# Two-layer hybrid block: windowed attention, bidirectional gated linear attention, spatial gating

A Trainium2 kernel in Tile, and a series of changes to it. Each change is traced through the code, then its result is given.

The kernel runs `L` = 2 layers over 512 tokens of width 1024, each mixing three branches under sigmoid gates and adding the result to the residual. Weights stream over the sync queue into `wr` tiles, ScalarE and VectorE split them into `F32R` high and low parts, and TensorE forms three products per block into `pm` tiles. Query and key rotation, `attention`, `gla`, `ln_v` and `spatial` are Python generators in `sides`. Each `advance` adds credit, and `step` draws from the first `WIDTH` = 2 generators; within an `advance`, a `yield None` parks a generator until the next call. Recorded accesses order readers and writers and decide when a tile's slot is released, and `pin` also keeps chosen instructions in program order.

## The inputs

The reference program's inputs, by name, type and shape:

~~~text
x: float32 [1, 512, 1024]
w_in: float32 [2, 1024, 8448]
norm_gain: float32 [2, 1024]
lb_logits: float32 [2, 1024]
hg_norm_gain: float32 [2, 4, 128]
sg_ln_gain: float32 [2, 512]
sg_ln_bias: float32 [2, 512]
w_spatial: float32 [2, 4, 128, 128]
b_spatial: float32 [2, 4, 128]
q_norm_gain: float32 [2, 64]
k_norm_gain: float32 [2, 64]
sink_logits: float32 [2, 8]
w_branch_a: float32 [2, 512, 1024]
w_branch_b: float32 [2, 512, 1024]
w_branch_c: float32 [2, 512, 1024]
w_out: float32 [2, 1024, 1024]
~~~

## The kernel

This version passes the check below.

~~~python
import numpy as np
import concourse.bass as bass
from concourse import mybir
from concourse.masks import make_identity
F32 = mybir.dt.float32
F32R = mybir.dt.float32r
I32 = mybir.dt.int32
AF = mybir.ActivationFunctionType
ALU = mybir.AluOpType
AX = mybir.AxisListType.X
PSUM = bass.MemoryType.PSUM
P = 128
D = 1024
T = 512
L = 2
NT = T // P
KT = D // P
H = 4
EPS = 1e-6
NEG = -3.0e38
GC1 = 0.044715
GC2 = 2.0 * 0.7978845608028654
C_QA, C_FF, C_FB, C_IA, C_ZA = 0, 512, 1024, 1536, 2048
C_UB, C_VB, C_ZB = 2560, 3072, 3584
C_QC, C_KV, C_ZC = 4096, 4608, 4864
C_GA, C_GB, C_GC = 5376, 6400, 7424
R_LNG, R_LNB, R_BS, R_GQ, R_GQS, R_GK, R_GKS, R_SINK, R_LEN = 0, 512, 1024, 1536, 1600, 1664, 1728, 1792, 1800
V_LB, V_HG, V_LEN = 0, 16, 24
def weight_plan():
    plan = []
    def nat(c):
        plan.append(("n", c, 0))
        plan.append(("n", c, 1))
    for c in (C_QC, C_QC + 256):
        nat(c)
    for g in range(2):
        plan.append(("z", g))
    nat(C_KV)
    for g in range(2, 4):
        plan.append(("z", g))
    for c in (C_IA, C_IA + 256):
        nat(c)
    for h in range(H):
        for c in (C_QA, C_FF, C_FB, C_ZA):
            plan.append(("t", c + P * h))
    for br, cg in ((2, C_GC), (0, C_GA), (1, C_GB)):
        if br == 0:
            nat(C_VB)
            nat(C_VB + 256)
            for g in range(4):
                plan.append(("t", C_UB + P * g))
                plan.append(("t", C_ZB + P * g))
        for j in range(KT):
            plan.append(("t", cg + P * j))
            if j % 2 == 0:
                plan.append(("b", br, j))
    for u in range(4):
        plan.append(("o", u, 0))
        plan.append(("o", u, 1))
    return plan
PLAN = weight_plan()
NW = len(PLAN)
def pack_weights(w_in, wa, wb, wc, wo):
    out = np.empty((L * NW, P, 1024), w_in.dtype)
    for l in range(L):
        wi = w_in[l].reshape(KT, P, -1)
        wcp = wc[l].reshape(2, 4, 64, D).transpose(1, 0, 2, 3)
        br = [w.reshape(4, P, D) for w in (wa[l], wb[l], wcp)]
        w2 = wo[l].reshape(KT, P, D)
        for i, it in enumerate(PLAN):
            if it[0] == "t":
                blk = wi[:, :, it[1] : it[1] + P]
            elif it[0] == "z":
                g = C_ZC + it[1] * 64
                blk = np.concatenate([wi[:, :, g : g + 64], wi[:, :, g + 256 : g + 320]], axis=2)
            elif it[0] == "n":
                blk = wi[4 * it[2] : 4 * it[2] + 4, :, it[1] : it[1] + 256]
            elif it[0] == "b":
                w = br[it[1]]
                j = it[2]
                blk = np.concatenate([w[:, :, j * P : (j + 1) * P], w[:, :, (j + 1) * P : (j + 2) * P]], axis=0)
            else:
                blk = w2[4 * it[2] : 4 * it[2] + 4, :, it[1] * 256 : it[1] * 256 + 256]
            out[l * NW + i] = blk.transpose(1, 0, 2).reshape(P, 1024)
    return out
def custom(tile, off, dims):
    a = tile[:]
    return bass.AP(a.tensor, a.offset + off, [list(a.ap[0])] + [list(d) for d in dims])
def hybrid_kernel(tc, x, wpk, brow, gainb, pvec, wsp, trig, amask, imask, out):
    nc = tc.nc
    from contextlib import ExitStack
    with ExitStack() as es:
        cp = es.enter_context(tc.tile_pool(name="const", bufs=1))
        wp = es.enter_context(tc.tile_pool(name="wts", bufs=4))
        sb = es.enter_context(tc.tile_pool(name="work", bufs=2))
        pp = es.enter_context(tc.tile_pool(name="psum", bufs=3, space=PSUM))
        dp = es.enter_context(tc.tile_pool(name="spill", bufs=1, space=bass.MemoryType.DRAM))
        build(nc, tc, cp, wp, sb, pp, dp, x, wpk, brow, gainb, pvec, wsp, trig, amask, imask, out)
N_RAW, N_HI, N_LO = 4, 4, 4
N_M4, N_T2, N_PM, N_PS = 19, 8, 3, 5
def build(nc, tc, cp, wp, sb, pp, dp, x, wpk, brow, gainb, pvec, wsp, trig, amask, imask, out):
    V, S, G, E = nc.vector, nc.scalar, nc.gpsimd, nc.tensor
    cnt = [0]
    def nm(s):
        cnt[0] += 1
        return f"{s}_{cnt[0]}"
    def m4(shape=(P, 1024), dt=F32):
        return sb.tile(list(shape), dt, name=nm("m4"), tag="m4", bufs=N_M4)
    def t2(shape=(P, 512), dt=F32):
        return sb.tile(list(shape), dt, name=nm("t2"), tag="t2", bufs=N_T2)
    def small(n):
        return sb.tile([P, n], F32, name=nm("sm"), tag="small", bufs=24)
    def ps_main(shape=(P, 512)):
        return pp.tile(list(shape), F32, name=nm("pm"), tag="pm", bufs=N_PM)
    def ps_side(shape=(P, 512), dt=F32):
        return pp.tile(list(shape), dt, name=nm("ps"), tag="ps", bufs=N_PS)
    wstate = {"loaded": 0, "conv": 0}
    raws, his, los = {}, {}, {}
    def w_load_to(i):
        while wstate["loaded"] < min(i, L * NW):
            k = wstate["loaded"]
            t = wp.tile([P, 1024], F32, name=nm("wr"), tag="wr", bufs=N_RAW)
            pin(nc.sync.dma_start(t, wpk[k]))
            raws[k] = t
            wstate["loaded"] += 1
    def w_conv_to(i, order=None):
        while wstate["conv"] < min(i, L * NW):
            k = wstate["conv"]
            w_load_to(k + 1)
            r = raws.pop(k)
            hi = wp.tile([P, 1024], F32R, name=nm("wh"), tag="wh", bufs=N_HI)
            lo = wp.tile([P, 1024], F32R, name=nm("wl"), tag="wl", bufs=N_LO)
            split(r, hi, lo, order)
            his[k], los[k] = hi, lo
            wstate["conv"] += 1
    def split(src, hi_dst, lo_dst, order=None):
        a = S.copy(hi_dst, src)
        b = V.tensor_tensor(lo_dst, src, hi_dst.bitcast(F32), ALU.subtract)
        if order is not None:
            order(a)
            order(b)
    pin = tc.keep_in_program_order
    wi = [0]
    def w_next():
        i = wi[0]
        wi[0] += 1
        w_conv_to(i + 1)
        return his[i], los[i]
    def w_ahead(n):
        w_conv_to(wi[0] + n)
        w_load_to(wi[0] + n + N_RAW)
    def x_tile(src, tb):
        t = m4()
        pin(nc.sync.dma_start(t, src[tb * P : (tb + 1) * P, :]))
        return t
    def load_gain(l):
        t = m4()
        pin(nc.sync.dma_start(t, gainb[l].partition_broadcast(P)))
        return t
    xt = [x_tile(x, 0)]
    w_load_to(1)
    gain = load_gain(0)
    w_load_to(2)
    xt += [x_tile(x, tb) for tb in range(1, NT)]
    x1 = dp.tile([T, D], F32, name="x1")
    touch = small(1)
    V.memset(touch, 0.0)
    S.activation(touch, touch, AF.Sigmoid)
    ident = cp.tile([P, P], F32, name="ident")
    make_identity(nc, ident)
    identr = cp.tile([P, P], F32R, name="identr")
    V.tensor_copy(identr, ident)
    warm = ps_side()
    for _ in range(32):
        E.matmul(warm[:, :P], ident, ident, start=True, stop=True)
    def rstd(ss, n, scale, eng, order=lambda ins: None):
        v, y, a = small(n), small(n), small(n)
        order(eng.tensor_scalar(v, ss, scale, EPS, ALU.mult, ALU.add))
        order(eng.tensor_scalar(y.bitcast(I32), v.bitcast(I32), -0.5, float(0x5F3759DF), ALU.mult, ALU.add))
        order(eng.tensor_scalar_mul(v, v, -0.5))
        for _ in range(3):
            order(eng.tensor_tensor(a, y, y, ALU.mult))
            order(eng.tensor_tensor(a, a, v, ALU.mult))
            order(eng.scalar_tensor_tensor(y, a, 1.5, y, ALU.add, ALU.mult))
        return y
    def rope_row(l):
        rr = cp.tile([P, R_LEN - R_GQ], F32, name=nm("rr"), tag="rr", bufs=1)
        pin(nc.sync.dma_start(rr, brow[l, R_GQ:].partition_broadcast(P)))
        return rr
    def rope_tables(rr, order=lambda ins: None):
        tabs = cp.tile([P, 4, NT, 64], F32, name=nm("tabs"), tag="tabs", bufs=1)
        for i, sc in enumerate((0.125, 0.125, 1.0, 1.0)):
            gb = rr[:, 64 * i : 64 * i + 64].unsqueeze(1).broadcast_to((P, NT, 64))
            order(V.scalar_tensor_tensor(tabs[:, i], trg[:, i % 2], sc, gb, ALU.mult, ALU.mult))
        return tabs
    def gate_consts(l, eng):
        br = cp.tile([P, R_GQ], F32, name=nm("br"), tag="br", bufs=1)
        eng.dma_start(br, brow[l, :R_GQ].partition_broadcast(P))
        ws = cp.tile([P, 4, P], F32, name=nm("ws"), tag="ws", bufs=1)
        eng.dma_start(ws, wsp[l])
        return br, ws
    class Prelude:
        def __init__(self, gain):
            self.gain = gain
            self.xs = {}
            self.r = {}
            self.hth = sb.tile([P, KT, T], F32R, name=nm("hth"), tag="hth", bufs=1)
            self.htl = sb.tile([P, KT, T], F32R, name=nm("htl"), tag="htl", bufs=1)
        def stats(self, tbs, eng, order=None, order2=lambda ins: None):
            n = len(tbs)
            ss = small(n)
            for i, tb in enumerate(tbs):
                self.xs[tb] = m4()
                a = S.activation(self.xs[tb], xt[tb], AF.Square, accum_out=ss[:, i : i + 1])
                if order is not None:
                    order(a)
            r = rstd(ss, n, 1.0 / D, eng, order2)
            for i, tb in enumerate(tbs):
                self.r[tb] = r[:, i : i + 1]
        def scale(self, tbs, order=lambda ins: None):
            for tb in tbs:
                order(V.scalar_tensor_tensor(self.xs[tb], xt[tb], self.r[tb], self.gain, ALU.mult, ALU.mult))
        def turn(self, tb, order=None):
            for half in range(2):
                pt = ps_side((P, 4, P))
                for k in range(4):
                    kk = half * 4 + k
                    E.transpose(pt[:, k, :], self.xs[tb][:, kk * P : (kk + 1) * P], ident)
                ks, ts = slice(4 * half, 4 * half + 4), slice(tb * P, (tb + 1) * P)
                split(pt, self.hth[:, ks, ts], self.htl[:, ks, ts], order)
    pre = Prelude(gain)
    pre.stats([0], V, pin)
    w_conv_to(1, pin)
    pre.scale([0])
    w_conv_to(2, pin)
    pre.stats([1], V, pin)
    pre.turn(0, pin)
    pre.scale([1])
    w_conv_to(3, pin)
    pre.turn(1, pin)
    w_conv_to(4, pin)
    pre.stats([2, 3], V, pin)
    trg = cp.tile([P, 2, NT, 64], F32, name="trg")
    pin(nc.sync.dma_start(trg, trig))
    rr = rope_row(0)
    w_load_to(N_RAW)
    am = cp.tile([P, 3 * P], F32, name="am")
    nc.sync.dma_start(am, amask)
    im = cp.tile([P, 5, 32], I32, name="im")
    nc.sync.dma_start(im, imask)
    pvc = cp.tile([P, V_LEN], F32, name="pvc")
    nc.sync.dma_start(pvc, pvec)
    lb = cp.tile([P, L, 8], F32, name="lb")
    oml = cp.tile([P, L, 8], F32, name="oml")
    def lower_bounds():
        lg = pvc[:, V_LB : V_LB + 16].rearrange("p (l c) -> p l c", l=L)
        mx = small(8)
        V.tensor_tensor(mx, lg[:, 0, :], lg[:, 1, :], ALU.max)
        ex = cp.tile([P, L, 8], F32, name="ex")
        for l in range(L):
            V.tensor_tensor(ex[:, l, :], lg[:, l, :], mx, ALU.subtract)
        S.activation(ex, ex, AF.Exp)
        den = small(8)
        V.tensor_tensor(den, ex[:, 0, :], ex[:, 1, :], ALU.add)
        rden = small(8)
        V.reciprocal(rden, den)
        for l in range(L):
            V.tensor_tensor(ex[:, l, :], ex[:, l, :], rden, ALU.mult)
        V.tensor_tensor(lb[:, 0, :], ex[:, 0, :], ex[:, 0, :], ALU.subtract)
        cs = small(8)
        V.tensor_tensor(cs, ex[:, 0, :], ex[:, 1, :], ALU.add)
        V.tensor_tensor(lb[:, 1, :], cs, ex[:, 0, :], ALU.subtract)
        V.tensor_scalar_max(lb, lb, 0.0)
        V.tensor_scalar(oml, lb, -1.0, 1.0, ALU.mult, ALU.add)
    def nat_pair(units, hth, htl, pair, mid=None):
        po = ps_main((P, 2, 256))
        for k in range(2):
            if k == 1 and mid is not None:
                mid()
            tb = 2 * pair + k
            n = 0
            for kt in range(8):
                wh, wl = units[kt // 4]
                o = (kt % 4) * 256
                lh = hth(kt, tb)
                ll = htl(kt, tb)
                for a, b in ((lh, wh), (ll, wh), (lh, wl)):
                    E.matmul(po[:, k, :], a, b[:, o : o + 256], start=n == 0, stop=n == 23)
                    n += 1
        return po
    def t_block(wh, wl, o, mvh, mvl, nk, mid=None):
        po = ps_main()
        n = 0
        for kt in range(nk):
            if kt == nk // 2 and mid is not None:
                mid()
            a = wh[:, o + kt * P : o + (kt + 1) * P]
            b = wl[:, o + kt * P : o + (kt + 1) * P]
            for s, m in ((a, mvh(kt)), (a, mvl(kt)), (b, mvh(kt))):
                E.matmul(po, s, m, start=n == 0, stop=n == 3 * nk - 1)
                n += 1
        return po
    sides = []
    credit = [0.0]
    turn = [0]
    WIDTH = 2
    def step(waiting):
        act = [g for g in sides[:WIDTH] if g not in waiting]
        if not act:
            return None
        turn[0] += 1
        g = act[turn[0] % len(act)]
        try:
            c = next(g)
        except StopIteration:
            sides.remove(g)
            return 0.0
        if c is None:
            waiting.append(g)
            return 0.0
        return c
    def advance(us):
        credit[0] += us
        waiting = []
        while sides and credit[0] > 0:
            c = step(waiting)
            if c is None:
                break
            credit[0] -= c
        credit[0] = min(credit[0], 2.0 * us if sides else 0.0)
    def flush(upto=()):
        while sides and (not upto or any(u in sides for u in upto)):
            step([])
        credit[0] = min(credit[0], 0.0)
    tabs = []
    for l in range(L):
        more = l + 1 < L
        hth, htl = pre.hth, pre.htl
        hg = pvc[:, V_HG + 4 * l : V_HG + 4 * l + 4]
        def hnat(t):
            return lambda kt, tb: t[:, kt, tb * P : (tb + 1) * P]
        def htok(t):
            return lambda kt: t[:, kt, :]
        hN = (hnat(hth), hnat(htl))
        hT = (htok(hth), htok(htl))
        def yget(ts):
            return lambda kt: ts[kt // 2][:, kt % 2, :]
        def ytiles():
            return [m4((P, 2, T), F32R) for _ in range(2)], [m4((P, 2, T), F32R) for _ in range(2)]
        def between(us, extra):
            if extra is not None:
                extra()
            advance(us)
        def nat_units(handlers, us, mids=()):
            n = len(handlers)
            u = []
            for pair in range(2):
                for i in range(n):
                    if pair == 0:
                        u.append((w_next(), w_next()))
                    extra = mids[i] if pair == 0 and i < len(mids) else None
                    po = nat_pair(u[i], *hN, pair, lambda: between(us, extra))
                    if pair == 1:
                        w_ahead(i + 1)
                    handlers[i](pair, po)
                    advance(us)
        def main_t():
            po = t_block(*w_next(), 0, *hT, KT, lambda: advance(2.6))
            w_ahead(1)
            return po
        qt = [None] * NT
        ktt = []
        vC = t2((P, NT, P))
        def norm_rope(src, nh, it, pair):
            w = 2 * nh * 64
            s4 = src.rearrange("p b (h d) -> p b h d", d=64)
            sq, a, b = t2(), t2(), t2()
            S.activation(sq[:, :w].rearrange("p (b n) -> p b n", b=2), src, AF.Square)
            a4 = a[:, :w].rearrange("p (b h d) -> p b h d", b=2, d=64)
            b4 = b[:, :w].rearrange("p (b h d) -> p b h d", b=2, d=64)
            tC = tabs[0][:, it, 2 * pair : 2 * pair + 2, :].unsqueeze(2).broadcast_to((P, 2, nh, 64))
            tS = tabs[0][:, it + 1, 2 * pair : 2 * pair + 2, :].unsqueeze(2).broadcast_to((P, 2, nh, 64))
            V.tensor_tensor(a4, s4, tC, ALU.mult)
            V.tensor_tensor(b4[:, :, :, 0:32], s4[:, :, :, 32:64], tS[:, :, :, 0:32], ALU.mult)
            V.tensor_tensor(b4[:, :, :, 32:64], s4[:, :, :, 0:32], tS[:, :, :, 32:64], ALU.mult)
            ss = small(2 * nh)
            V.tensor_reduce(ss, sq[:, :w].rearrange("p (h d) -> p h d", d=64), AX, ALU.add)
            V.tensor_tensor(a[:, :w], a[:, :w], b[:, :w], ALU.add)
            r = rstd(ss, 2 * nh, 1.0 / 64, V)
            return a[:, :w].rearrange("p (h d) -> p h d", d=64), r.unsqueeze(2).broadcast_to((P, 2 * nh, 64))
        def rope_q(u, pair, po):
            q8, r = norm_rope(po, 4, 0, pair)
            yield 3.0
            yield None
            V.tensor_tensor(q8, q8, r, ALU.mult)
            qn = m4((P, 8, P), F32R)
            split(q8, qn[:, :, 0:64], qn[:, :, 64:128])
            yield None
            yield None
            yield None
            yield None
            yield None
            yield None
            for k in range(2):
                tb = 2 * pair + k
                if qt[tb] is None:
                    qt[tb] = m4((P, 8, P), F32R)
                pt = ps_side((P, 4, P), F32R)
                for i in range(4):
                    E.transpose(pt[:, i, :], qn[:, 4 * k + i, :], identr)
                S.copy(qt[tb][:, 4 * u : 4 * u + 4, :], pt.bitcast(F32))
            yield 0.5
        def rope_k(pair, po):
            S.copy(vC[:, 2 * pair : 2 * pair + 2, :], po[:, :, 128:256])
            k4, r = norm_rope(po[:, :, 0:128], 2, 2, pair)
            yield 1.5
            yield None
            V.tensor_tensor(k4, k4, r, ALU.mult)
            k8 = k4.unsqueeze(2).broadcast_to((P, 4, 2, 64))
            kn = m4((P, 2, 4, 2, 64), F32R)
            split(k8, kn[:, 0], kn[:, 1])
            yield None
            yield None
            if not ktt:
                ktt.extend((m4((P, 2, T), F32R), m4((P, 2, T), F32R)))
            for hl in range(2):
                pt = ps_side((P, 4, P), F32R)
                for i in range(4):
                    E.transpose(pt[:, i, :], kn[:, hl, i].rearrange("p a d -> p (a d)"), identr)
                dst = ktt[hl][:, :, 2 * pair * P : 2 * (pair + 1) * P].rearrange("p h (b t) -> p b h t", b=2)
                S.copy(dst, pt.bitcast(F32).rearrange("p (b h) t -> p b h t", b=2))
            yield 0.5
        def begin(g):
            next(g)
            sides.append(g)
        def do_q(u):
            return lambda pair, po: begin(rope_q(u, pair, po))
        def do_kv(pair, po):
            begin(rope_k(pair, po))
        def attention(qb):
            k0, k1 = max(qb - 1, 0), min(qb + 2, NT)
            nkb = k1 - k0
            nk = nkb * P
            off = (k0 - qb + 1) * P
            rc, dn, mxs, m, esk = small(8), small(8), small(8), small(8), small(8)
            sms = []
            for h in range(8):
                g = h // 4
                if h % 2 == 0:
                    sm2 = m4((P, 2, nk))
                sms.append(sm2[:, h % 2, :])
                sp = ps_side()
                E.matmul(sp[:, :nk], qt[qb][:, h, :], ktt[0][:, g, k0 * P : k1 * P], start=True, stop=False)
                E.matmul(sp[:, :nk], qt[qb][:, h, :], ktt[1][:, g, k0 * P : k1 * P], start=False, stop=True)
                V.tensor_tensor_reduce(
                    sms[h], sp[:, :nk], am[:, off : off + nk], 1.0, NEG, ALU.add, ALU.max, mxs[:, h : h + 1]
                )
                yield 0.5
                if h == 3:
                    yield None
            V.tensor_tensor(m, mxs, sink, ALU.max)
            V.tensor_tensor(esk, sink, m, ALU.subtract)
            V.tensor_scalar_mul(m, m, -1.0)
            for h in range(8):
                S.activation(sms[h], sms[h], AF.Exp, bias=m[:, h : h + 1], accum_out=dn[:, h : h + 1])
            S.activation(esk, esk, AF.Exp)
            V.tensor_tensor(dn, dn, esk, ALU.add)
            V.reciprocal(rc, dn)
            yield 0.5
            yield None
            for h in range(8):
                V.tensor_scalar_mul(sms[h], sms[h], rc[:, h : h + 1])
            yield 2.0
            yield None
            yield None
            po = ps_side((P, 4, P))
            pes = {}
            for kb in range(nkb + 1):
                if kb < nkb:
                    for g in range(2):
                        pt = ps_side((P, 4, P))
                        for i in range(4):
                            E.transpose(pt[:, i, :], sms[4 * g + i][:, kb * P : (kb + 1) * P], ident)
                        pes[kb, g] = t2((P, 4, P))
                        S.copy(pes[kb, g], pt)
                if kb > 0:
                    for g in range(2):
                        E.matmul(
                            po[64 * g : 64 * g + 64],
                            vC[:, k0 + kb - 1, 64 * g : 64 * g + 64],
                            pes[kb - 1, g],
                            start=kb == 1,
                            stop=kb == nkb,
                            tile_position=(0, 64 * g),
                        )
                yield 0.0
                yield None
            o = t2((P, 4, P))
            qs = slice(qb * P, (qb + 1) * P)
            for i in range(2):
                V.tensor_tensor(o[:, 2 * i : 2 * i + 2], po[:, 2 * i : 2 * i + 2], szc[i][:, :, qs], ALU.mult)
                split(o[:, 2 * i : 2 * i + 2], yCh[i][:, :, qs], yCl[i][:, :, qs])
            yield 1.5
        def rest_of_prelude():
            for tb in (2, 3):
                pre.turn(tb)
        def second_half():
            pre.scale([2, 3], pin)
            if not tabs:
                tabs.append(rope_tables(rr, pin))
        sink = rr[:, R_SINK - R_GQ : R_SINK - R_GQ + 8]
        nat_units([do_q(0), do_q(1)], 2.6, (second_half, rest_of_prelude))
        szc = [m4((P, 2, T)) for _ in range(2)]
        for g in range(4):
            if g == 2:
                nat_units([do_kv], 2.6)
                if l == 0:
                    lower_bounds()
            po = main_t()
            sg = t2()
            S.activation(sg, po, AF.Sigmoid)
            V.tensor_tensor(szc[g // 2][:, g % 2, :], po, sg, ALU.mult)
            advance(2.6)
        flush()
        yCh, yCl = ytiles()
        att = [attention(qb) for qb in range(NT)]
        sides.extend(att)
        vA = [m4((P, 2, 512)) for _ in range(2)]
        def do_ia(u):
            def f(pair, po):
                S.copy(vA[pair][:, :, u * 256 : (u + 1) * 256], po)
            return f
        nat_units([do_ia(0), do_ia(1)], 2.6)
        yAh, yAl = ytiles()
        br, ws = gate_consts(l, nc.sync)
        def gates(po, d, h, ff, kd):
            sf, sk = t2(), t2()
            S.activation(sf, po, AF.Sigmoid)
            S.activation(sk, po, AF.Sigmoid, scale=-1.0)
            c = 4 * d + h
            o, b = oml[:, l, c : c + 1], lb[:, l, c : c + 1]
            V.tensor_scalar(ff[:, 1 - d, :], sf, o, b, ALU.mult, ALU.add)
            V.tensor_scalar_mul(kd[:, d, :], sk, o)
        def gla(h, q, ff, kd, sz):
            ksum = t2()
            V.tensor_tensor(ksum, kd[:, 0, :], kd[:, 1, :], ALU.add)
            qd = m4((P, 2, T))
            V.tensor_tensor(qd, ff, q.unsqueeze(1).broadcast_to((P, 2, T)), ALU.mult)
            cb = ps_side((P, 4, 4, 32))
            pc = sb.tile([P, 4, 32], F32, name=nm("pc"), tag="pc", bufs=2)
            pm = m4((P, 4, 256))
            def q_op(t0, m):
                if m < 32:
                    return custom(qd, t0, ([2 * m, 16 // m], [T + m, 2], [1, m]))
                return qd[:, (t0 // m) & 1, t0 : t0 + min(m, P)]
            def k_mix(m):
                kx = t2()
                S.copy(
                    kx.rearrange("p (g b m) -> p g b m", b=2, m=m), custom(kd, 0, ([2 * m, nb // 2], [T + m, 2], [1, m]))
                )
                return kx
            def k_op(t0, m):
                return kd[:, (t0 // m) & 1, t0 : t0 + min(m, P)]
            def compact(slot, kk, qq):
                for j in range(16):
                    p0 = 32 * (j % 4)
                    E.matmul(
                        cb[p0 : p0 + 32, slot, j // 4, :], kk(32 * j), qq(32 * j),
                        start=True, stop=True, tile_position=(0, p0),
                    )
            def diag_dst(off, n):
                return custom(pm, off, ([512, 2], [384, 2], [1, n]))
            m, lvl, nb = 1, 0, T
            kx = k_mix(m)
            yield 1.5
            yield None
            compact(0, lambda t: ksum[:, t : t + 32], lambda t: q[:, t : t + 32])
            V.tensor_copy(pc, cb[:, 0])
            while m < 256:
                if m <= 8:
                    slot = (lvl + 1) % 4
                    compact(slot, lambda t: kx[:, t : t + 32], lambda t: q_op(t, m))
                    V.copy_predicated(pc, im[:, lvl, :].unsqueeze(1).broadcast_to((P, 4, 32)), cb[:, slot])
                elif m <= 32:
                    if m == 16:
                        dg = ps_side((P, 4, P))
                    for j in range(16):
                        jq = j if m == 16 else j ^ 1
                        p0, f0 = 32 * (j % 4), 32 * (jq % 4)
                        E.matmul(
                            dg[p0 : p0 + 32, j // 4, f0 : f0 + 32],
                            kx[:, 32 * j : 32 * j + 32] if m == 16 else k_op(32 * j, m),
                            q_op(32 * jq, m),
                            start=True, stop=True, tile_position=(0, p0),
                        )
                elif m == 64:
                    for j in range(8):
                        p0, f0 = 64 * (j % 2), 64 * ((j ^ 1) % 2)
                        E.matmul(
                            dg[p0 : p0 + 64, j // 2, f0 : f0 + 64], k_op(64 * j, m), q_op(64 * (j ^ 1), m),
                            start=True, stop=True, tile_position=(0, p0),
                        )
                    S.copy(diag_dst(0, P), dg.rearrange("p (a b) t -> p a b t", a=2))
                    for qu in range(4):
                        pr = slice(32 * qu, 32 * qu + 32)
                        V.copy_predicated(
                            diag_dst(32 * qu, 32)[pr],
                            im[pr, 4, :].unsqueeze(1).unsqueeze(1).broadcast_to((32, 2, 2, 32)),
                            pc[pr].rearrange("p (a b) t -> p a b t", a=2),
                        )
                else:
                    l128 = ps_side((P, 4, P))
                    for c in range(4):
                        E.matmul(l128[:, c, :], k_op(P * c, m), q_op(P * (c ^ 1), m), start=True, stop=True)
                    S.copy(
                        custom(pm, 128, ([512, 2], [128, 2], [1, P])), l128.rearrange("p (a b) t -> p a b t", a=2)
                    )
                ng = nb // 2
                fv = ff.rearrange("p s (g b) -> p s g b", b=2)
                for side in range(2):
                    for t, d in ((qd, side), (kd, 1 - side)):
                        v = t[:, side, :].rearrange("p (g b m) -> p g b m", b=2, m=m)[:, :, side, :]
                        f = fv[:, d, :, 1 - side]
                        V.tensor_tensor(v, v, f.unsqueeze(2).broadcast_to((P, ng, m)), ALU.mult)
                if m < 128:
                    ffn = sb.tile([P, 2, ng], F32, name=nm("f2"), tag=f"f2_{h % 2}_{lvl % 2}", bufs=1)
                    V.tensor_tensor(ffn, fv[:, :, :, 0], fv[:, :, :, 1], ALU.mult)
                    ff = ffn
                m *= 2
                nb //= 2
                lvl += 1
                if m <= 16:
                    kx = k_mix(m)
                yield 1.8
                yield None
            kt = ps_side((P, 4, P))
            for c in range(4):
                E.transpose(kt[:, c, :], k_op(P * c, m), ident)
            kts = t2((P, 4, P))
            S.copy(kts, kt)
            yield None
            st = ps_side((P, 2, P))
            for hf in range(2):
                for c in range(2):
                    E.matmul(
                        st[:, hf, :], kts[:, 2 * hf + c, :], vA[hf][:, c, h * P : (h + 1) * P], start=c == 0, stop=c == 1
                    )
            sts = t2((P, 2, P))
            S.copy(sts, st)
            yield None
            po = ps_side((P, 4, P))
            for t in range(4):
                hf = t // 2
                for c in range(2):
                    E.matmul(
                        po[:, t, :],
                        pm[:, 2 * hf + c, (t % 2) * P : (t % 2 + 1) * P],
                        vA[hf][:, c, h * P : (h + 1) * P],
                        start=c == 0,
                        stop=False,
                    )
                E.matmul(po[:, t, :], q_op(P * t, m), sts[:, 1 - hf, :], start=False, stop=True)
            y = t2((P, 4, P))
            S.activation(y, po, AF.Square)
            ss = small(4)
            V.tensor_reduce(ss, y, AX, ALU.add)
            r = rstd(ss, 4, 1.0 / P, V)
            yield 0.7
            yield None
            yield None
            V.tensor_tensor(y, po, r.unsqueeze(2).broadcast_to((P, 4, P)), ALU.mult)
            yield 0.7
            yield None
            pt = ps_side()
            for t in range(4):
                E.transpose(pt[:, t * P : (t + 1) * P], y[:, t, :], ident)
            yf = t2()
            V.tensor_tensor(yf, pt, sz, ALU.mult)
            split(yf, yAh[h // 2][:, h % 2, :], yAl[h // 2][:, h % 2, :])
            yield 1.5
        glas = []
        for h in range(H):
            po = main_t()
            q = sb.tile([P, T], F32, name=nm("q"), tag="q", bufs=2)
            S.copy(q, po)
            advance(2.6)
            ff, kd = m4((P, 2, T)), m4((P, 2, T))
            for d in range(2):
                po = main_t()
                gates(po, d, h, ff, kd)
                advance(2.6)
            po = main_t()
            sz = sb.tile([P, T], F32, name=nm("sz"), tag="sz", bufs=2)
            S.activation(sz, po, AF.Sigmoid)
            V.scalar_tensor_tensor(sz, po, hg[:, h : h + 1], sz, ALU.mult, ALU.mult)
            g = gla(h, q, ff, kd, sz)
            glas.append(g)
            sides.append(g)
            advance(2.6)
        acc = []
        def merge(yh, yl, fn):
            pend = None
            for j in range(KT):
                po = main_t()
                sg = t2()
                S.activation(sg, po, AF.Sigmoid)
                if j % 2 == 0:
                    pend = w_next()
                advance(2.6)
                po = t_block(*pend, (j % 2) * 512, yget(yh), yget(yl), 4)
                w_ahead(1)
                fn(j, po, sg)
                advance(2.6)
        def acc_c(j, po, sg):
            if j % 2 == 0:
                acc.append(m4((P, 2, T)))
            V.tensor_tensor(acc[j // 2][:, j % 2, :], po, sg, ALU.mult)
        def acc_a(j, po, sg):
            V.tensor_tensor(sg, po, sg, ALU.mult)
            a = acc[j // 2][:, j % 2, :]
            V.tensor_tensor(a, a, sg, ALU.add)
        flush(att)
        merge(yCh, yCl, acc_c)
        vg = [m4((P, 2, 512)) for _ in range(2)]
        uz = []
        yBh, yBl = ytiles()
        def gelu(po, dst, tmp):
            S.activation(tmp, po, AF.Square)
            V.tensor_scalar(tmp, tmp, GC1, 1.0, ALU.mult, ALU.add)
            V.tensor_tensor(tmp, po, tmp, ALU.mult)
            S.activation(tmp, tmp, AF.Sigmoid, scale=GC2)
            V.tensor_tensor(dst, po, tmp, ALU.mult)
        def do_vb(u):
            def f(pair, po):
                tmp = t2((P, 2, 256))
                gelu(po, vg[pair][:, :, u * 256 : (u + 1) * 256], tmp)
            return f
        nat_units([do_vb(0), do_vb(1)], 2.6)
        def ln_v():
            mv = small(8)
            mv2 = mv.rearrange("p (n c) -> p n c", c=2)
            for n in range(NT):
                st = small(6)
                V.bn_stats(st, vg[n // 2][:, n % 2, :])
                V.bn_aggr(mv2[:, n, :], st)
            r = rstd(mv2[:, :, 1], NT, 1.0, V)
            yield 2.5
            yield None
            for n in range(NT):
                v = vg[n // 2][:, n % 2, :]
                V.tensor_scalar(v, v, mv2[:, n, 0:1], r[:, n : n + 1], ALU.subtract, ALU.mult)
                V.tensor_tensor(v, v, br[:, R_LNG : R_LNG + 512], ALU.mult)
                V.tensor_tensor(v, v, br[:, R_LNB : R_LNB + 512], ALU.add)
                yield 1.5
        def spatial(g):
            po = ps_side((P, 4, P))
            for n in range(NT):
                E.matmul(po[:, n, :], vg[n // 2][:, n % 2, g * P : (g + 1) * P], ws[:, g, :], start=True, stop=True)
            y = t2((P, 4, P))
            bs = br[:, R_BS + g * P : R_BS + (g + 1) * P].unsqueeze(1).broadcast_to((P, 4, P))
            V.tensor_tensor(y, po, bs, ALU.add)
            yf = y.rearrange("p n t -> p (n t)")
            u = uz[g // 2][:, g % 2, :]
            V.tensor_tensor(yf, yf, u, ALU.mult)
            split(yf, yBh[g // 2][:, g % 2, :], yBl[g // 2][:, g % 2, :])
            yield 2.0
        lnv = ln_v()
        sides.append(lnv)
        if more:
            rr = rope_row(l + 1)
            tabs[0] = rope_tables(rr)
        spat = []
        for g in range(4):
            if g % 2 == 0:
                uz.append(m4((P, 2, T)))
            po = main_t()
            u = uz[g // 2][:, g % 2, :]
            tmp = t2()
            gelu(po, u, tmp)
            advance(2.6)
            po = main_t()
            tmp = t2()
            S.activation(tmp, po, AF.Sigmoid)
            V.tensor_tensor(tmp, po, tmp, ALU.mult)
            V.tensor_tensor(u, u, tmp, ALU.mult)
            advance(2.6)
        flush([lnv] + glas)
        for g in range(4):
            sides.append(spatial(g))
        merge(yAh, yAl, acc_a)
        flush()
        mgh, mgl = [], []
        def acc_b(j, po, sg):
            if j % 2 == 0:
                mgh.append(m4((P, 2, T), F32R))
                mgl.append(m4((P, 2, T), F32R))
            V.tensor_tensor(sg, po, sg, ALU.mult)
            a = acc[j // 2][:, j % 2, :]
            V.tensor_tensor(a, a, sg, ALU.add)
            split(a, mgh[j // 2][:, j % 2, :], mgl[j // 2][:, j % 2, :])
        merge(yBh, yBl, acc_b)
        def mnat(ts):
            return lambda kt, tb: ts[kt // 2][:, kt % 2, tb * P : (tb + 1) * P]
        xt = [x_tile(x if l == 0 else x1, tb) for tb in range(NT)]
        if more:
            pre = Prelude(load_gain(l + 1))
        mN = (mnat(mgh), mnat(mgl))
        def out_pair(un, u, pair, mid=None):
            po = nat_pair(un, *mN, pair, mid)
            for k in range(2):
                tb = 2 * pair + k
                xv = xt[tb][:, u * 256 : (u + 1) * 256]
                pin(V.tensor_tensor(xv, xv, po[:, k, :], ALU.add))
                if not more:
                    S.dma_start(out[tb * P : (tb + 1) * P, u * 256 : (u + 1) * 256], xv)
                elif u == 3:
                    S.dma_start(x1[tb * P : (tb + 1) * P, :], xt[tb])
            if more and u == 3:
                pre.stats([2 * pair, 2 * pair + 1], V, None, pin)
        for u in range(2):
            un = (w_next(), w_next())
            out_pair(un, u, 0)
            out_pair(un, u, 1)
            w_ahead(2)
        un = [(w_next(), w_next()) for _ in range(2)]
        out_pair(un[0], 2, 0)
        out_pair(un[1], 3, 0)
        out_pair(un[0], 2, 1, (lambda: pre.scale([0, 1], pin)) if more else None)
        w_ahead(1)
        def first_turns():
            pre.turn(0)
            pre.turn(1)
        out_pair(un[1], 3, 1, first_turns if more else None)
        w_ahead(2)
def host_arrays(inputs):
    a = {k: np.asarray(v) for k, v in inputs.items()}
    ct = np.ascontiguousarray
    f = a["x"].dtype
    arrays = {}
    arrays["x"] = ct(a["x"].reshape(T, D))
    arrays["wpk"] = pack_weights(a["w_in"], a["w_branch_a"], a["w_branch_b"], a["w_branch_c"], a["w_out"])
    def swap(g):
        return np.concatenate([g[:, 32:], g[:, :32]], axis=1)
    qg, kg = a["q_norm_gain"], a["k_norm_gain"]
    arrays["brow"] = ct(
        np.concatenate(
            [
                a["sg_ln_gain"],
                a["sg_ln_bias"],
                a["b_spatial"].reshape(L, 512),
                qg,
                swap(qg),
                kg,
                swap(kg),
                a["sink_logits"],
            ],
            axis=1,
        )
    )
    arrays["gainb"] = ct(a["norm_gain"])
    lbl = a["lb_logits"].reshape(L, 8, P).transpose(2, 0, 1).reshape(P, 16)
    hgt = a["hg_norm_gain"].transpose(2, 0, 1).reshape(P, 8)
    arrays["pvec"] = ct(np.concatenate([lbl, hgt], axis=1))
    arrays["wsp"] = ct(a["w_spatial"].transpose(0, 3, 1, 2))
    half = 32
    inv = (10000.0 ** (-np.arange(half, dtype=np.float64) / half)).astype(np.float32)
    ang = np.arange(T, dtype=np.float32)[:, None] * inv[None, :]
    c = np.cos(ang.astype(np.float64)).astype(np.float32)
    s = np.sin(ang.astype(np.float64)).astype(np.float32)
    cc = np.concatenate([c, c], axis=1).reshape(NT, P, 64).transpose(1, 0, 2)
    sn = np.concatenate([-s, s], axis=1).reshape(NT, P, 64).transpose(1, 0, 2)
    arrays["trig"] = ct(np.stack([cc, sn], axis=1))
    qi, ki = np.arange(P)[:, None], np.arange(P)[None, :]
    arrays["amask"] = ct(
        np.concatenate(
            [np.where(ki >= qi, 0.0, NEG), np.zeros((P, P)), np.where(ki <= qi, 0.0, NEG)], axis=1
        ).astype(np.float32)
    )
    si, ti = (np.arange(P) % 32)[:, None], np.arange(32)[None, :]
    xr = si ^ ti
    masks = [(xr >= m) & (xr < 2 * m) for m in (1, 2, 4, 8)] + [xr < 16]
    arrays["imask"] = ct(np.stack(masks, axis=1).astype(np.int32))
    assert arrays["x"].dtype == f
    return arrays
NAMES = ["x", "wpk", "brow", "gainb", "pvec", "wsp", "trig", "amask", "imask"]
def kernel(**inputs):
    import concourse.bacc as bacc
    import concourse.tile as tile
    from concourse.bass_utils import run_bass_kernel_spmd
    arrays = host_arrays(inputs)
    nc = bacc.Bacc("TRN2", target_bir_lowering=False, num_devices=1)
    args = [
        nc.dram_tensor(f"in_{n}", arrays[n].shape, mybir.dt.from_np(arrays[n].dtype), kind="ExternalInput").ap()
        for n in NAMES
    ]
    out = nc.dram_tensor("out_0_dram", (T, D), F32, kind="ExternalOutput").ap()
    with tile.TileContext(nc) as tc:
        hybrid_kernel(tc, *args, out)
    r = run_bass_kernel_spmd(nc, [{f"in_{n}": arrays[n] for n in NAMES}], core_ids=[0])
    return r.results[0]["out_0_dram"].reshape(1, T, D)
~~~

## The check

Each version is built for the chip and then run in the instruction-level simulator with its race detector on. The run must end, and the outputs must be finite and agree with the reference within bounds. A version can fail by a data race (a PSUM bank conflict among them), a semaphore race, a deadlock, NaN or inf, wrong values, a read of memory that it has not written, or a refusal by the build. The simulator fills memory that was never written with NaN and refuses most reads of bytes that still belong to an earlier tile. Tile gives a tile its slot at its first write; tiles of one tag take their slots in the order in which the code first writes them, while other ready work may be reordered; a deadlock over slots is found when the kernel is built.

## Change 1, to the kernel above

~~~diff
--- before.py
+++ after.py
@@ -623,7 +623,7 @@
                         f = fv[:, d, :, 1 - side]
                         V.tensor_tensor(v, v, f.unsqueeze(2).broadcast_to((P, ng, m)), ALU.mult)
                 if m < 128:
-                    ffn = sb.tile([P, 2, ng], F32, name=nm("f2"), tag=f"f2_{h % 2}_{lvl % 2}", bufs=1)
+                    ffn = sb.tile([P, 2, ng], F32, name=nm("f2"), tag="f2", bufs=2)
                     V.tensor_tensor(ffn, fv[:, :, :, 0], fv[:, :, :, 1], ALU.mult)
                     ff = ffn
                 m *= 2
~~~

The change puts every `ffn` tile of every head under the single tag `f2` with two buffers, where each head parity and level parity had its own one-buffer tag. Two things are to be checked: whether two `gla` generators interleaved by `step` can always give the next `ffn` a slot while its source `ff` is still held, and whether each `ffn` is kept until its last reader.

Each `gla` writes seven `ffn` tiles, at `m` = 1 to 64. A tile is last read one level later, by the four multiplies that use `f` and, below `m` = 128, by the `V.tensor_tensor(ffn, ...)` that writes the next tile. One generator holds one slot between levels and needs two at each write after its first.

`step` draws from `sides[:WIDTH]`. Following `credit` in layer 0, head 0 traces `m` = 1, 2, 4, 8 in the fourth to seventh `advance` calls of head 1, and `sides.append(g)` then adds head 1. The eighth call traces head 0's `m` = 16. In head 2's first call `turn` is 153, so `act[1]`, head 1, writes its `m` = 1 tile; head 0's `m` = 32 write follows.

At that write head 0's `m` = 16 tile and head 1's `m` = 1 tile fill both slots. The first is freed only after the waiting multiply has read it. The second is freed only after head 1's `m` = 2 write, which code order puts behind the waiting one. Retention holds, since no slot leaves a tile with a pending reader, and that closes the circle.

Verdict: it deadlocks.

Result: the version deadlocked.

~~~text
DeadlockException: Deadlock detected!
Tile br_1047_6853 (needed by I-6854, InstDMACopy from kernel.py::198) is waiting for a slot of tag 'br' of pool 'const' (bufs=1); all of that tag's slots are held by br_233_1409.
Tile ws_1048_6855 (needed by I-6856, InstDMACopy from kernel.py::200) is waiting for a slot of tag 'ws' of pool 'const' (bufs=1); all of that tag's slots are held by ws_234_1411.
Tile f2_377_2214 (needed by I-2215, InstTensorTensor from kernel.py::627) is waiting for a slot of tag 'f2' of pool 'work' (bufs=2); all of that tag's slots are held by f2_373_2137, f2_375_2190.
Tile pm_424_2571 (needed by I-2572, InstMatmult from kernel.py::300) is waiting for a slot of tag 'pm' of pool 'psum' (bufs=3); all of that tag's slots are held by pm_387_2282, pm_400_2386, pm_417_2507.
[cut]
~~~

## Change 2, to the kernel above

~~~diff
--- before.py
+++ after.py
@@ -173,25 +173,25 @@
     warm = ps_side()
     for _ in range(32):
         E.matmul(warm[:, :P], ident, ident, start=True, stop=True)
-    def rstd(ss, n, scale, eng, order=lambda ins: None):
+    def rstd(ss, n, scale, eng):
         v, y, a = small(n), small(n), small(n)
-        order(eng.tensor_scalar(v, ss, scale, EPS, ALU.mult, ALU.add))
-        order(eng.tensor_scalar(y.bitcast(I32), v.bitcast(I32), -0.5, float(0x5F3759DF), ALU.mult, ALU.add))
-        order(eng.tensor_scalar_mul(v, v, -0.5))
+        eng.tensor_scalar(v, ss, scale, EPS, ALU.mult, ALU.add)
+        eng.tensor_scalar(y.bitcast(I32), v.bitcast(I32), -0.5, float(0x5F3759DF), ALU.mult, ALU.add)
+        eng.tensor_scalar_mul(v, v, -0.5)
         for _ in range(3):
-            order(eng.tensor_tensor(a, y, y, ALU.mult))
-            order(eng.tensor_tensor(a, a, v, ALU.mult))
-            order(eng.scalar_tensor_tensor(y, a, 1.5, y, ALU.add, ALU.mult))
+            eng.tensor_tensor(a, y, y, ALU.mult)
+            eng.tensor_tensor(a, a, v, ALU.mult)
+            eng.scalar_tensor_tensor(y, a, 1.5, y, ALU.add, ALU.mult)
         return y
     def rope_row(l):
         rr = cp.tile([P, R_LEN - R_GQ], F32, name=nm("rr"), tag="rr", bufs=1)
         pin(nc.sync.dma_start(rr, brow[l, R_GQ:].partition_broadcast(P)))
         return rr
-    def rope_tables(rr, order=lambda ins: None):
+    def rope_tables(rr):
         tabs = cp.tile([P, 4, NT, 64], F32, name=nm("tabs"), tag="tabs", bufs=1)
         for i, sc in enumerate((0.125, 0.125, 1.0, 1.0)):
             gb = rr[:, 64 * i : 64 * i + 64].unsqueeze(1).broadcast_to((P, NT, 64))
-            order(V.scalar_tensor_tensor(tabs[:, i], trg[:, i % 2], sc, gb, ALU.mult, ALU.mult))
+            pin(V.scalar_tensor_tensor(tabs[:, i], trg[:, i % 2], sc, gb, ALU.mult, ALU.mult))
         return tabs
     def gate_consts(l, eng):
         br = cp.tile([P, R_GQ], F32, name=nm("br"), tag="br", bufs=1)
@@ -206,7 +206,7 @@
             self.r = {}
             self.hth = sb.tile([P, KT, T], F32R, name=nm("hth"), tag="hth", bufs=1)
             self.htl = sb.tile([P, KT, T], F32R, name=nm("htl"), tag="htl", bufs=1)
-        def stats(self, tbs, eng, order=None, order2=lambda ins: None):
+        def stats(self, tbs, eng, order=None):
             n = len(tbs)
             ss = small(n)
             for i, tb in enumerate(tbs):
@@ -214,12 +214,12 @@
                 a = S.activation(self.xs[tb], xt[tb], AF.Square, accum_out=ss[:, i : i + 1])
                 if order is not None:
                     order(a)
-            r = rstd(ss, n, 1.0 / D, eng, order2)
+            r = rstd(ss, n, 1.0 / D, eng)
             for i, tb in enumerate(tbs):
                 self.r[tb] = r[:, i : i + 1]
-        def scale(self, tbs, order=lambda ins: None):
+        def scale(self, tbs):
             for tb in tbs:
-                order(V.scalar_tensor_tensor(self.xs[tb], xt[tb], self.r[tb], self.gain, ALU.mult, ALU.mult))
+                V.scalar_tensor_tensor(self.xs[tb], xt[tb], self.r[tb], self.gain, ALU.mult, ALU.mult)
         def turn(self, tb, order=None):
             for half in range(2):
                 pt = ps_side((P, 4, P))
@@ -332,9 +332,7 @@
         while sides and (not upto or any(u in sides for u in upto)):
             step([])
         credit[0] = min(credit[0], 0.0)
-    tabs = []
     for l in range(L):
-        more = l + 1 < L
         hth, htl = pre.hth, pre.htl
         hg = pvc[:, V_HG + 4 * l : V_HG + 4 * l + 4]
         def hnat(t):
@@ -472,7 +470,6 @@
                 V.tensor_scalar_mul(sms[h], sms[h], rc[:, h : h + 1])
             yield 2.0
             yield None
-            yield None
             po = ps_side((P, 4, P))
             pes = {}
             for kb in range(nkb + 1):
@@ -505,9 +502,9 @@
             for tb in (2, 3):
                 pre.turn(tb)
         def second_half():
-            pre.scale([2, 3], pin)
-            if not tabs:
-                tabs.append(rope_tables(rr, pin))
+            pre.scale([2, 3])
+            tabs.append(rope_tables(rr))
+        tabs = []
         sink = rr[:, R_SINK - R_GQ : R_SINK - R_GQ + 8]
         nat_units([do_q(0), do_q(1)], 2.6, (second_half, rest_of_prelude))
         szc = [m4((P, 2, T)) for _ in range(2)]
@@ -623,7 +620,7 @@
                         f = fv[:, d, :, 1 - side]
                         V.tensor_tensor(v, v, f.unsqueeze(2).broadcast_to((P, ng, m)), ALU.mult)
                 if m < 128:
-                    ffn = sb.tile([P, 2, ng], F32, name=nm("f2"), tag=f"f2_{h % 2}_{lvl % 2}", bufs=1)
+                    ffn = sb.tile([P, 2, ng], F32, name=nm("f2"), tag="f2", bufs=2)
                     V.tensor_tensor(ffn, fv[:, :, :, 0], fv[:, :, :, 1], ALU.mult)
                     ff = ffn
                 m *= 2
@@ -766,9 +763,6 @@
             yield 2.0
         lnv = ln_v()
         sides.append(lnv)
-        if more:
-            rr = rope_row(l + 1)
-            tabs[0] = rope_tables(rr)
         spat = []
         for g in range(4):
             if g % 2 == 0:
@@ -802,7 +796,9 @@
         def mnat(ts):
             return lambda kt, tb: ts[kt // 2][:, kt % 2, tb * P : (tb + 1) * P]
         xt = [x_tile(x if l == 0 else x1, tb) for tb in range(NT)]
+        more = l + 1 < L
         if more:
+            rr = rope_row(l + 1)
             pre = Prelude(load_gain(l + 1))
         mN = (mnat(mgh), mnat(mgl))
         def out_pair(un, u, pair, mid=None):
@@ -810,13 +806,13 @@
             for k in range(2):
                 tb = 2 * pair + k
                 xv = xt[tb][:, u * 256 : (u + 1) * 256]
-                pin(V.tensor_tensor(xv, xv, po[:, k, :], ALU.add))
+                V.tensor_tensor(xv, xv, po[:, k, :], ALU.add)
                 if not more:
                     S.dma_start(out[tb * P : (tb + 1) * P, u * 256 : (u + 1) * 256], xv)
                 elif u == 3:
                     S.dma_start(x1[tb * P : (tb + 1) * P, :], xt[tb])
             if more and u == 3:
-                pre.stats([2 * pair, 2 * pair + 1], V, None, pin)
+                pre.stats([2 * pair, 2 * pair + 1], V)
         for u in range(2):
             un = (w_next(), w_next())
             out_pair(un, u, 0)
@@ -825,7 +821,7 @@
         un = [(w_next(), w_next()) for _ in range(2)]
         out_pair(un[0], 2, 0)
         out_pair(un[1], 3, 0)
-        out_pair(un[0], 2, 1, (lambda: pre.scale([0, 1], pin)) if more else None)
+        out_pair(un[0], 2, 1, (lambda: pre.scale([0, 1])) if more else None)
         w_ahead(1)
         def first_turns():
             pre.turn(0)
~~~

The change drops most `pin` ordering on VectorE, builds `tabs` anew in each layer, layer 1's from a later-loaded `rr`, removes one `yield None` in `attention`, and gives all `ffn` tiles tag `f2`. Two things are to be checked: whether two `f2` slots suffice for the `gla` generators as `step` interleaves them, and whether the one-buffer `rr` and `tabs` are released before the second layer rewrites them.

In `attention` a single `yield None` now follows `yield 2.0`. Following `credit`, head 0's `gla` traces `m` = 1 to 32 in the second to seventh `advance` calls of head 1, and `m` = 64 in the eighth, where head 1's generator only reaches its opening `yield 1.5` and the `yield None` behind it. Head 1 writes its `m` = 1 tile in head 2's first call, the call in which head 0 traces `m` = 128, the last reader of its seventh tile. Head 1's `m` = 2 comes one call later. Heads 2 and 3 also start after their predecessor's `m` = 64. Layer 1 enters with `turn` of the other parity, which swaps order inside a call but leaves the state of the `gla` generators after each call equal. At most two tiles are live, and every release needs only earlier code.

Layer 0's `rr` is read by the four table writes and by `sink` in `attention`; `flush(att)` precedes `rr = rope_row(l + 1)`. Its `tabs` is read by six `norm_rope` calls, all begun before the `flush()` that precedes attention. Layer 1's writes therefore wait only for earlier code. The dropped pins leave recorded data dependencies in force.

Verdict: it passes the check.

Result: the version passed the check.

## Change 3, to the kernel above

~~~diff
--- before.py
+++ after.py
@@ -505,9 +505,9 @@
             for tb in (2, 3):
                 pre.turn(tb)
         def second_half():
-            pre.scale([2, 3], pin)
-            if not tabs:
-                tabs.append(rope_tables(rr, pin))
+            pre.scale([2, 3])
+            tabs.append(rope_tables(rr))
+        tabs = []
         sink = rr[:, R_SINK - R_GQ : R_SINK - R_GQ + 8]
         nat_units([do_q(0), do_q(1)], 2.6, (second_half, rest_of_prelude))
         szc = [m4((P, 2, T)) for _ in range(2)]
@@ -623,7 +623,7 @@
                         f = fv[:, d, :, 1 - side]
                         V.tensor_tensor(v, v, f.unsqueeze(2).broadcast_to((P, ng, m)), ALU.mult)
                 if m < 128:
-                    ffn = sb.tile([P, 2, ng], F32, name=nm("f2"), tag=f"f2_{h % 2}_{lvl % 2}", bufs=1)
+                    ffn = sb.tile([P, 2, ng], F32, name=nm("f2"), tag="f2", bufs=2)
                     V.tensor_tensor(ffn, fv[:, :, :, 0], fv[:, :, :, 1], ALU.mult)
                     ff = ffn
                 m *= 2
~~~

The change has `second_half` scale unpinned and build `tabs` unpinned in every layer, keeping the early next-layer build, and moves all `ffn` tiles to a two-buffer tag `f2`. Two things are to be checked: whether the second layer's repeated `rope_tables` call finds `rr` intact and the `tabs` slot free, and whether interleaved `gla` generators always find a free `f2` slot for the next `ffn`.

In layer 0 `rr = rope_row(l + 1)` loads layer 1's row, and `tabs[0] = rope_tables(rr)` builds a tile from it. Layer 1 sets `tabs = []`, and `second_half` builds again from that `rr`. In layer 1 `more` is false, so no further `rope_row` overwrites the row. The early tile has four writers and no reader, so its slot frees after them. The first place holds.

Each `ffn` is last read one level later, and the write of the next `ffn` is among its readers. Layer 0's `credit` count has head 0's `gla` at `m` = 16 in head 1's eighth `advance` call, with head 1 already in `sides[:WIDTH]`. In head 2's first call head 1 writes its `m` = 1 tile, then head 0 reaches its `m` = 32 write.

Both `f2` slots are then taken, by head 0's `m` = 16 tile and head 1's `m` = 1 tile. The former needs the waiting multiply, which reads it. The latter needs head 1's `m` = 2 write, which the tag's code order puts behind the waiting write. Neither slot can be released, and the build stops.

Verdict: it deadlocks.

Result: the version deadlocked.

~~~text
DeadlockException: Deadlock detected!
Tile br_1048_6858 (needed by I-6859, InstDMACopy from kernel.py::198) is waiting for a slot of tag 'br' of pool 'const' (bufs=1); all of that tag's slots are held by br_233_1409.
Tile ws_1049_6860 (needed by I-6861, InstDMACopy from kernel.py::200) is waiting for a slot of tag 'ws' of pool 'const' (bufs=1); all of that tag's slots are held by ws_234_1411.
Tile f2_377_2214 (needed by I-2215, InstTensorTensor from kernel.py::627) is waiting for a slot of tag 'f2' of pool 'work' (bufs=2); all of that tag's slots are held by f2_373_2137, f2_375_2190.
Tile pm_424_2571 (needed by I-2572, InstMatmult from kernel.py::300) is waiting for a slot of tag 'pm' of pool 'psum' (bufs=3); all of that tag's slots are held by pm_387_2282, pm_400_2386, pm_417_2507.
[cut]
~~~

## Change 4, to the kernel above

~~~diff
--- before.py
+++ after.py
@@ -503,7 +503,7 @@
             yield 1.5
         def rest_of_prelude():
             for tb in (2, 3):
-                pre.turn(tb)
+                pre.turn(tb, pin)
         def second_half():
             pre.scale([2, 3], pin)
             if not tabs:
~~~

The change passes `pin` to `pre.turn` in `rest_of_prelude`, so the split copies and subtracts for blocks 2 and 3 keep program order in both layers. Two things are to be checked: whether no pinned split waits on work that the pinned order puts behind it, and whether the `ps` slots feeding those splits are freed without needing a later pinned instruction.

`rest_of_prelude` runs in the second unit of pair 0, after `second_half` ran in the first. It traces four splits, two halves for each of blocks 2 and 3. Each copy reads `pt`, and each subtract reads `pt` and the copied half. `pt` holds transposes of `self.xs[tb]`, written by `pre.scale([2, 3], pin)` earlier in the code. `hth` and `htl` received their slots in the turns of blocks 0 and 1. On VectorE the next pinned work behind the splits is `out_pair`'s residual adds; on ScalarE it is layer 1's own copies. The splits read nothing produced there, so the pinned order contains no circle.

The `ps` tag has five slots. Each of the four `pt` tiles is released by its own copy and subtract. In layer 0 the earlier `ps` tiles are `warm`, which has no reader, and those of blocks 0 and 1, read by their own splits. In layer 1 they belong to generators drained by `flush()`, or to `first_turns`. The one rope generator already begun has only run `norm_rope`, which takes no `ps` tile. Every release stands earlier in the code.

Verdict: it passes the check.

Result: the version passed the check.

## Change 5, on top of change 2

~~~diff
--- before.py
+++ after.py
@@ -187,11 +187,11 @@
         rr = cp.tile([P, R_LEN - R_GQ], F32, name=nm("rr"), tag="rr", bufs=1)
         pin(nc.sync.dma_start(rr, brow[l, R_GQ:].partition_broadcast(P)))
         return rr
-    def rope_tables(rr):
+    def rope_tables(rr, order=lambda ins: None):
         tabs = cp.tile([P, 4, NT, 64], F32, name=nm("tabs"), tag="tabs", bufs=1)
         for i, sc in enumerate((0.125, 0.125, 1.0, 1.0)):
             gb = rr[:, 64 * i : 64 * i + 64].unsqueeze(1).broadcast_to((P, NT, 64))
-            pin(V.scalar_tensor_tensor(tabs[:, i], trg[:, i % 2], sc, gb, ALU.mult, ALU.mult))
+            order(V.scalar_tensor_tensor(tabs[:, i], trg[:, i % 2], sc, gb, ALU.mult, ALU.mult))
         return tabs
     def gate_consts(l, eng):
         br = cp.tile([P, R_GQ], F32, name=nm("br"), tag="br", bufs=1)
~~~

The change gives `rope_tables` an `order` argument that defaults to doing nothing, so its four VectorE writes of `tabs` are no longer pinned in either layer. Two things are to be checked: whether every `norm_rope` read of `tabs` still follows the writes for its layer, and whether the single `tabs` and `rr` slots can be handed to the second layer with those writes free to move.

`norm_rope` reads `tabs[0]` through `tC` and `tS`, in three VectorE multiplies. In each layer `second_half` runs as the middle hook of the first `nat_pair`, and `begin(rope_q(...))` is called only after that pair returns, so the list already holds that layer's tile. The Trainium skill, page "VectorE: DVE Perf Modes", says that a same-engine read after a write is not safe without a semaphore. The recorded write and read of one tile supply that dependency with or without `order`, so moving the four writes cannot put them after a reader.

The `tabs` tag has one slot. Layer 0's tile has four writers and six `norm_rope` readers, four from `rope_q` and two from `rope_k`, all begun before layer 0's attention. Layer 1's first write waits for those accesses, and all precede it in code. Layer 1's `rr` waits for layer 0's table writes and the `sink` reads, which `flush(att)` has traced before `rr = rope_row(l + 1)`. That row's load stays pinned on the sync queue and needs no later load. Both slots pass on, and no `yield` moves.

Verdict: it passes the check.

Result: the version passed the check.

## Change 6, to the kernel above

~~~diff
--- before.py
+++ after.py
@@ -816,7 +816,7 @@
                 elif u == 3:
                     S.dma_start(x1[tb * P : (tb + 1) * P, :], xt[tb])
             if more and u == 3:
-                pre.stats([2 * pair, 2 * pair + 1], V, None, pin)
+                pre.stats([2 * pair, 2 * pair + 1], V)
         for u in range(2):
             un = (w_next(), w_next())
             out_pair(un, u, 0)
@@ -825,7 +825,7 @@
         un = [(w_next(), w_next()) for _ in range(2)]
         out_pair(un[0], 2, 0)
         out_pair(un[1], 3, 0)
-        out_pair(un[0], 2, 1, (lambda: pre.scale([0, 1], pin)) if more else None)
+        out_pair(un[0], 2, 1, (lambda: pre.scale([0, 1])) if more else None)
         w_ahead(1)
         def first_turns():
             pre.turn(0)
~~~

The change removes `pin` from the `rstd` chain of the next layer's `pre.stats` and from `pre.scale([0, 1])` at the end of a layer, leaving the residual adds pinned. Two things are to be checked: whether the still-pinned adds and `pre.scale([2, 3], pin)` never hold back what the unpinned work needs, and whether the `small` and `m4` slots that work uses come free in code order.

The 16 pinned adds read `xt` and `po`. `pre.stats([0, 1])` comes after `out_pair(un[1], 3, 0)`, so the eight adds for blocks 0 and 1 precede it in code; the other statistics follow the last add. `pre.scale([0, 1])` needs only the first statistics, `xt[0]`, `xt[1]` and `gain`. The matmuls that feed the last adds share TensorE with the transposes of `first_turns`, which need `self.xs[0]` and `self.xs[1]` and so, of the adds, only those first eight. `pre.scale([2, 3], pin)` stands behind all 16 adds and reads statistics traced before it. No unpinned input lies behind a pinned instruction that waits for it.

Each `stats` takes four `small` tiles, `ss`, `v`, `y` and `a`: eight of 24 slots. The two `y` tiles are last read by the two scales, before layer 1's first `norm_rope` takes more. For `m4`, eight `mgh` and `mgl` tiles, four `xt`, one gain and four `xs` make 17 of 19. `acc`, `yBh` and `yBl` have their last reads inside `merge(yBh, yBl, acc_b)`, which is earlier code. All claims are met in code order.

Verdict: it passes the check.

Result: the version passed the check.

## Change 7, on top of change 4

~~~diff
--- before.py
+++ after.py
@@ -766,9 +766,6 @@
             yield 2.0
         lnv = ln_v()
         sides.append(lnv)
-        if more:
-            rr = rope_row(l + 1)
-            tabs[0] = rope_tables(rr)
         spat = []
         for g in range(4):
             if g % 2 == 0:
~~~

The change deletes the block that, after `ln_v` is queued, loads the next layer's `rr` and replaces `tabs[0]` with tables built from it. Two things are to be checked: whether `norm_rope` in the second layer reads a `tabs[0]` holding that layer's query and key gains, and whether `sink` in the second layer is sliced from an `rr` holding that layer's sink logits.

`tabs = []` stands before the layer loop, and `second_half` calls `rope_tables(rr, pin)` only under `if not tabs:`. In layer 0 the list is empty, so one tile is built from `rr = rope_row(0)`: columns 0 to 255 hold that layer's query and key gains, plain and swapped. With the block gone, nothing assigns `tabs[0]` again. In layer 1 the list has one entry, the guard is false, and `norm_rope` multiplies all queries and keys by tables carrying layer 0's gains. The first place fails.

`rr` also has no second assignment, so `brow[1, R_GQ:]` is never loaded. Layer 1's `sink = rr[:, R_SINK - R_GQ : R_SINK - R_GQ + 8]` takes columns 256 to 263 of layer 0's row. `attention` uses these eight logits in `V.tensor_tensor(m, mxs, sink, ALU.max)` and in `esk`, which enters every denominator `dn`. The second place fails too.

Both tiles were written and stay held for these readers, so nothing reads NaN or waits for a slot. Layer 1's attention uses another layer's gains and sinks, and its finite output is wrong.

Verdict: it gives wrong values.

Result: the version gave wrong values.

~~~text
output 0 (1, 512, 1024): relative error 2.090e-02 (under 2e-2 is asked for); farthest at (0, 255, 393): 0.3989849090576172 for -0.8601763248443604
~~~
